# A change to a kernel

A Trainium2 kernel in raw Bass. Each change is traced through the code before it is run; then its result is given, and at the end why.

## The inputs

From the reference program:

~~~python
D_MODEL = 1024
BATCH = 1
SEQ = 128
DEPTH = 2
DEC_BATCH = 1
DEC_SEQ = 256
PAST_LEN = 128
GRID_W = 64
N_MIXERS = 2
N_DIFF = (DEPTH + 1) // 2
N_MLA = DEPTH // 2
N_MOD = 9
D_FF = 2816
DIFF_HEADS = 8
DIFF_HD = 64
DIFF_VD = 2 * DIFF_HD
MLA_HEADS = 16
MLA_NOPE = 64
MLA_ROPE = 32
MLA_QK = MLA_NOPE + MLA_ROPE
MLA_VD = 64
Q_RANK = 768
KV_RANK = 256
ROPE_THETA = 10000.0
EPS = 1e-6
Q_BLOCK = 128
DIFF_SCALE = DIFF_HD ** -0.5
MLA_SCALE = MLA_QK ** -0.5
kernel_name = "diffmla_macaron_adaln_prefix_step"
~~~

The reference program's inputs, by name, type and shape:

~~~text
x_prompt: float32 [1, 128, 1024]
x_sample: float32 [1, 256, 1024]
c: float32 [1, 1024]
cache_diff_k: float32 [1, 1, 128, 8, 2, 64]
cache_diff_v: float32 [1, 1, 128, 8, 128]
cache_mla_ckv: float32 [1, 1, 128, 256]
cache_mla_kpe: float32 [1, 1, 128, 32]
c_ctx: float32 [1024]
w_mod: float32 [2, 1024, 9216]
b_mod: float32 [2, 9216]
norm_g: float32 [2, 3, 1024]
ffn_w_in: float32 [2, 2, 1024, 5632]
ffn_w_out: float32 [2, 2, 2816, 1024]
diff_w_qkv: float32 [1, 1024, 3072]
diff_q_norm: float32 [1, 64]
diff_k_norm: float32 [1, 64]
diff_lambda: float32 [1, 4, 64]
diff_subln: float32 [1, 128]
diff_w_o: float32 [1, 1024, 1024]
mla_w_down: float32 [1, 1024, 1056]
mla_q_a_norm: float32 [1, 768]
mla_kv_a_norm: float32 [1, 256]
mla_w_q_up: float32 [1, 768, 1536]
mla_w_kv_up: float32 [1, 256, 2048]
mla_q_norm: float32 [1, 96]
mla_k_norm: float32 [1, 96]
mla_w_o: float32 [1, 1024, 1024]
~~~

## The kernel

This version passes the check below. Parts that the changes do not touch are left out, as marked.

~~~python
import math
from contextlib import ExitStack
import concourse.bass as bass
from concourse import mybir
import numpy as np
F32 = mybir.dt.float32
F32R = mybir.dt.float32r
ALU = mybir.AluOpType
ACT = mybir.ActivationFunctionType
AX = mybir.AxisListType
D = 1024
FF = 2816
P = 128
KD = D // P
KF = FF // P
T = 384
# ... lines 17 to 20 left out
NB = T // P
EPS = 1e-6
# ... lines 23 to 69 left out
def build_step(nc, d, o):
    ctx = ExitStack()
    with ctx:
        def sem(name):
            return ctx.enter_context(nc.semaphore(name))
# ... lines 75 to 92 left out
        sqacc = sb("sqacc", [P, T])
        square = sb("square", [P, T])
        wshift = sb("wshift", [P, 2, 4])
        var = sb("var", [P, NB])
        rstd = sb("rstd", [P, NB])
        std = sb("std", [P, NB])
# ... lines 99 to 103 left out
        ones = sb("ones", [P, P])
        ident = sb("ident", [P, P])
        epsc = sb("epsc", [P, 1])
        nhalf = sb("nhalf", [P, 8])
# ... lines 108 to 126 left out
        cond = sb("cond", [P, 2, D], where=early)
        ffn = ExitStack()
        wm = sb("wm", [P, WM_SLOTS, D], where=ffn)
        mod_prod = sb("mod_prod", [P, D], where=ffn)
# ... lines 131 to 141 left out
        with ExitStack() as part:
            v_all = sb("v_all", [P, 4, D], where=part)
            dqT = sb("dqT", [P, DIFF_HEADS, T], where=part)
            dkT = sb("dkT", [P, DIFF_HEADS, 4 * P], where=part)
            with ExitStack() as part2:
                qn = sb("qn", [P, NB, D], where=part2)
                kn = sb("kn", [P, 4, D], where=part2)
# ... lines 149 to 164 left out
        with ExitStack() as part:
            mv_all = sb("mv_all", [P, 4, D], where=part)
# ... lines 167 to 189 left out
        cn = mkT_flat[:, 0:NB * D].rearrange("p (b c) -> p b c", b=NB)
        cks = mkT_flat[:, NB * D:NB * (D + KV_RANK)].rearrange("p (b c) -> p b c", b=NB)
# ... lines 192 to 200 left out
        squares_all = wm[:].rearrange("p a b -> p (a b)")[:, 0:KD * T].rearrange("p (k t) -> p k t", k=KD)
# ... lines 202 to 205 left out
        ps = ctx.enter_context(nc.psum_tensor("ps", [P, 8, ROW], F32))
# ... lines 207 to 217 left out
        panel_used = sem("panel_used")
        wmf_loaded = [sem(f"wmf_loaded{i}") for i in range(KD)]
        condT_in = sem("condT_in")
        condT_zero = sem("condT_zero")
        condT_ready = sem("condT_ready")
        pick_ready = sem("pick_ready")
        zeros_ready = sem("zeros_ready")
        x_half_in = sem("x_half_in")
        rows_ready = sem("rows_ready")
        rows_copied = sem("rows_copied")
        first_mods = sem("first_mods")
        wm_loaded = [sem(f"wm_loaded{i}") for i in range(WM_SLOTS)]
        pool_consts = sem("pool_consts")
        dve_consts = sem("dve_consts")
        cond_ready = sem("cond_ready")
        out_ready = sem("out_ready")
        x_squared = sem("x_squared")
        x_done = sem("x_done")
# ... lines 236 to 243 stand in the diff
        half_hi = sem("half_hi")
        half_lo = sem("half_lo")
        raw_used = sem("raw_used")
        blk_tmp = sem("blk_tmp")
        blk_full = sem("blk_full")
        blk_hi = sem("blk_hi")
        blk_lo = sem("blk_lo")
        bc_ready = sem("bc_ready")
        h_tmp = sem("h_tmp")
        h_lat = sem("h_lat")
        h_ctx = sem("h_ctx")
        h_ctx_act = sem("h_ctx_act")
        h_hi_done = sem("h_hi_done")
        h_lo_done = sem("h_lo_done")
        gains = sem("gains")
        shift_ready = sem("shift_ready")
        xg_hi_done = sem("xg_hi_done")
        xg_lo_done = sem("xg_lo_done")
# ... lines 262 to 333 left out
                     "qup": "w_qup", "kvup": "w_kvup"}[name]]
            if name == "qup":
                return arr[4 * i:4 * i + 4]
            if name == "kvup":
                return arr[3 * i + (0 if i == 0 else -2):]
            return arr[i] if name in ("in", "out", "wo") else arr
        norms = [("in", 0), ("qkv", 0), ("in", 1), ("in", 2), ("down", 0), ("in", 3)]
        ffns = [("in", i) for i in range(4)]
        residuals = [("out", 0), ("wo", 0), ("out", 1), ("out", 2), ("wo", 1), ("out", 3)]
        DEFER = {2: 0, 3: 1, 5: 2}
        SUMS_AFTER = {2: 3, 3: 2, 5: 2}
        ROOT_COPY = {0: 1, 2: 2, 3: 3, 5: 4}
        PLAIN = {1: 0, 4: 1}
        HALF = 1024
        RAW = 2
        HALF_NO = {n: i for i, n in enumerate((0, 1, 2, PHASE["out", 0][0] + 2 * KD + 1, PHASE["wo", 0][0] + 1,
                                               PHASE["wo", 0][0] + 3, PHASE["in", 1][0] + 3, PHASE["in", 2][0] + 3,
                                               PHASE["out", 2][0] + 2 * KD + 1, PHASE["wo", 1][0],
# ... lines 352 to 357 stand in the diff
                on_act = k % 2 == 0 if n in DEFER else n in PLAIN and k == 1
                CTX_COUNT[n, k] = (on_act, 1 + sum(1 for a, _ in CTX_COUNT.values() if a == on_act))
        def context_done(n, k):
            on_act, count = CTX_COUNT[n, k]
            return (h_ctx_act if on_act else h_ctx), count
        def first_bank(k):
            return 6 if k % 2 else 2
        def rows_bank(k):
            return 3 if k % 2 else 7
        def xg_of(n):
            return (hx_hi, hx_lo) if n == 3 else (xg_hi, xg_lo)
        def xg_val(n, k):
            return KD * DEFER[n] + k + 1
        def temp(n, k):
            return hn[:, k % 3, :] if n in DEFER else hf[:, k % 4, :]
        def bank_pair(m):
            return (0, 4, 2)[m % 3]
        RES_BASE = {ph: KD * n for n, ph in enumerate(residuals)}
# ... lines 376 to 412 left out
        def ddst(t):
            if t < 6:
                return dqT[:, 4 * (t // 3):4 * (t // 3) + 4, (t % 3) * P:(t % 3 + 1) * P]
            g, slot = divmod(t - 6, 4)
            return dkT[:, 4 * g:4 * g + 4, slot * P:(slot + 1) * P]
        PIECES = (((0, 0, (0, 1, 2)), (2, 3 * P, (3,))), ((1, 0, (0, 1, 2)),))
        def pieces(u):
            return PIECES[u % 2]
        def sums(u, c):
            return drs[:, (u // 2) % 4, c, 0::2] if u % 2 == 0 else drs[:, (u // 2) % 4, c, 1:2]
        def exps_upto(u, per):
            return per * (3 * (u // 2) + (2 if u % 2 == 0 else 3))
        def mla_head(u):
            return 2 * (u // 4) + u % 2
        def mla_pieces(u):
            return PIECES[(u // 2) % 2]
        def mla_exps(u):
            return 6 * (u // 4) + (2, 4, 5, 6)[u % 4]
# ... lines 431 to 437 stand in the diff
            return 16 * (q // WM_SLOTS + 1)
        block = ctx.enter_context(nc.Block())
        @block.sync
        def _(sp):
            def load(n, name, i, at):
                slot, width = n % SLOTS, PHASE[name, i][2]
                if n >= SLOTS:
                    sp.wait_ge(panel_used, n - SLOTS + 1)
                sp.dma_start(w_raw[:, slot, 0:width], src_of(name, i)[at]).then_inc(w_loaded[slot], 16)
            def load_mod(q):
                j = q - FIRST_MODS
                if j >= WM_SLOTS:
                    sp.wait_ge(mod_step, 2 * (j - WM_SLOTS + 1))
                sp.dma_start(wm[:, j % WM_SLOTS, :], d["w_mod"][j]).then_inc(wm_loaded[j % WM_SLOTS], 16)
            sp.dma_start(cond_raw, d["condT"]).then_inc(condT_in, 16)
            sp.dma_start(x[:, 0:KD // 2, :], d["xT"][:, 0:KD // 2, :]).then_inc(x_half_in, 16)
            sp.dma_start(x[:, KD // 2:KD, :], d["xT"][:, KD // 2:KD, :]).then_inc(x_in, 16)
            for k in range(KD):
# ... lines 456 to 462 left out
            sp.wait_ge(ss_ready, 1)
# ... lines 464 to 477 left out
            assert asked == MODS
            for k in range(0, KD - 2, 2):
                sp.wait_ge(x_done, RES_BASE["out", 3] + k + 2)
                sp.dma_start(o["yT"][k:k + 2].rearrange("k p t -> p k t"), x[:, k:k + 2, :]).then_inc(y_done, 16)
            sp.wait_ge(x_done, RES_BASE["out", 3] + KD - 1)
            sp.dma_start(o["yT"][KD - 2], x[:, KD - 2, :]).then_inc(y_done, 16)
            sp.wait_ge(x_last, 1)
            sp.dma_start(o["yT"][KD - 1][:, LAT], x[:, KD - 1, LAT]).then_inc(y_done, 16)
            sp.wait_ge(x_done, RES_BASE["out", 3] + KD)
            sp.dma_start(o["yT"][KD - 1][:, CTX], x[:, KD - 1, CTX]).then_inc(y_done, 16)
            sp.wait_ge(y_done, 16 * (KD // 2 + 2))
        @block.gpsimd
        def _(pool):
            nc.gpsimd.memset(condT, 0.0).then_inc(condT_zero, 1)
            nc.gpsimd.memset(ident[:], 0.0).then_inc(pool_consts, 1)
            nc.gpsimd.memset(ones[:], 1.0).then_inc(pool_consts, 1)
            pool.wait_ge(pool_consts, 2)
# ... lines 495 to 502 stand in the diff
                                        ALU.pow).then_inc(orin_ready, 1)
                pool.wait_ge(orin_ready, h + 1)
                if h >= 2:
                    pool.wait_ge(oT_ready, h - 1)
                nc.gpsimd.tensor_tensor(onrm[:, h % 2], oraw[:, h % 2],
                                        orin[:, h % 2, :].unsqueeze(2).to_broadcast([P, NB, DIFF_VD]),
                                        ALU.mult).then_inc(on_done, 1)
        @block.scalar
        def _(act):
            def high(n):
                name, i, width = PANEL[n]
                slot = n % SLOTS
                act.wait_ge(w_loaded[slot], 16 * (n // SLOTS + 1))
                if n >= SLOTS:
                    act.wait_ge(panel_used, n - SLOTS + 1)
                nc.scalar.activation(w_hi[:, slot, 0:width], w_raw[:, slot, 0:width], ACT.Copy).then_inc(w_hi_done, 1)
            def high_of(name, i, k):
                high(PHASE[name, i][0] + k)
            def high_half(n, half):
                slot = n % SLOTS
                act.wait_ge(w_loaded[slot], 16 * (n // SLOTS + 1))
                if n >= SLOTS:
                    act.wait_ge(panel_used, n - SLOTS + 1)
                cols = half_cols(n, half)
                nc.scalar.activation(w_hi[:, slot, cols], w_raw[:, slot, cols], ACT.Copy).then_inc(
# ... lines 528 to 534 stand in the diff
                act.wait_ge(h_tmp, lat_val(n, k))
                if n == 0:
                    act.wait_ge(gains, 2 * k + 2)
                nc.scalar.activation(temp(n, k)[:, LAT], temp(n, k)[:, LAT], ACT.Identity, bias=shift,
                                     scale=gm).then_inc(h_lat, 1)
            def contexts(n, k, gm, shift):
                act.wait_ge(h_tmp, lat_val(n, k))
                nc.scalar.activation(temp(n, k)[:, CTX], temp(n, k)[:, CTX], ACT.Identity, bias=shift,
                                     scale=gm).then_inc(h_ctx_act, 1)
            def h_high(n, k):
                act.wait_ge(h_lat, lat_val(n, k))
                act.wait_ge(*context_done(n, k))
                nc.scalar.activation(h_hi[:, k, :], temp(n, k), ACT.Copy).then_inc(h_hi_done, 1)
            def norm(n, layer, part):
                shift = 72 * layer + 24 * part
                i = PLAIN[n]
                root(n)
                for b in range(NB):
                    blk = slice(b * P, (b + 1) * P)
                    c = 1 if b < 2 else 0
                    act.wait_ge(blk_tmp, NB * i + b + 1)
                    nc.scalar.activation(h_hi[:, 0, blk], temp(n, 0)[:, blk], ACT.Identity,
                                         bias=modc[:, shift, c:c + 1], scale=gmul[:, 0, c:c + 1]).then_inc(blk_hi, 1)
                for k in range(1, KD):
                    latents(n, k, gmul[:, k, 1:2], modc[:, shift + k, 1:2])
                    if k == 1:
                        contexts(n, k, gmul[:, k, 0:1], modc[:, shift + k, 0:1])
                    h_high(n, k)
                    if k == (5 if n == 1 else KD - 1):
                        high_of(*norms[n], 2)
            def first_norm():
# ... lines 566 to 571 stand in the diff
                    elif k == KD // 2:
                        act.wait_ge(x_in, 16)
                    nc.scalar.activation(squares_all[:, k, :], x[:, k, :], ACT.Square).then_inc(x_squared, 1)
                def copied(k):
                    act.wait_ge(rows_ready, k + 1)
                    if k >= 2:
                        act.wait_ge(first_mods, k - 1)
                    nc.scalar.activation(rowm[:, k % 2, :], ps[:, rows_bank(k), 0:2 * P],
                                         ACT.Copy).then_inc(rows_copied, 1)
                def normed(k):
                    latents(0, k, gmul[:, k, 1:2], modc[:, k, 1:2])
# ... lines 583 to 594 stand in the diff
                copied(2)
                h_high(0, 1)
                to_tile(2)
                h_high(0, 2)
                high_half(1, 0)
                high_half(1, 1)
                for k in range(3, KD):
# ... lines 602 to 607 stand in the diff
                act.wait_ge(shift_ready, 2 * DEFER[n] + 1)
                for s, seg in SEGS:
                    ins = nc.scalar.activation(xg_of(n)[0][:, k, seg], x[:, k, seg], ACT.Copy, scale=gmul[:, k, s:s + 1])
                ins.then_inc(xg_hi_done, 1)
            def late_norm(f, n, layer, part):
                shift = 72 * layer + 24 * part
# ... lines 614 to 620 stand in the diff
                    latents(n, k, gmul[:, k, 1:2], modc[:, shift + k, 1:2])
                    if k % 2 == 0:
                        contexts(n, k, gmul[:, k, 0:1], modc[:, shift + k, 0:1])
                    if n == 3:
                        if k < KD - 1:
                            act.wait_ge(xg_used, k + 1)
                        else:
                            act.wait_ge(panel_used, base + 2)
                    h_high(n, k)
                    if k == 3 or k == 5:
                        high_half(base + 3, k // 4)
                for m in range(2):
                    act.wait_ge(scaled_out, 2 * DEFER[n] + m + 1)
                    for s, seg in SEGS:
                        ins = nc.scalar.activation(sg[:, m, seg], sg[:, m, seg], ACT.Silu, bias=wshift[:, m, s:s + 1])
                    ins.then_inc(silu_done, 1)
                for m in range(2):
                    act.wait_ge(prod_ready, KF * f + m + 1)
                    nc.scalar.activation(g_hi[:, m, :], prod[:, m, :], ACT.Copy).then_inc(g_hi_done, 1)
            def squares(rb, k):
                act.wait_ge(x_done, rb + k + 1)
                if k > 1:
                    act.wait_ge(sq_added, adds(rb // KD + 1, k - 1))
                nc.scalar.activation(square[:] if k else sqacc[:], x[:, k, :], ACT.Square).then_inc(x_squared, 1)
            def ffn_in(f, start=0):
                base = PHASE["in", f][0]
                for m in range(start, KF):
                    if m > 0:
                        high(base + m + 2)
                    act.wait_ge(panel_used, base + m + 1)
                    nc.scalar.activation(sg[:, m % 2, :], ps[:, bank_pair(m), 0:T], ACT.Silu).then_inc(silu_done, 1)
                    act.wait_ge(prod_ready, KF * f + m + 1)
                    nc.scalar.activation(g_hi[:, m, :], prod[:, m % 2, :], ACT.Copy).then_inc(g_hi_done, 1)
            def ffn_out(f, late=None):
                base = PHASE["out", f][0]
                if f < 3:
                    nc.scalar.activation(var[:], var[:], ACT.Sqrt)
                for j in range(2 * KD):
                    if base + j + 2 < PANELS and j < 2 * KD - 1:
                        high(base + j + 2)
                    if j == 2 * KD - 1 and f in (0, 2):
                        high_half(base + j + 2, 0)
                    if j % 2 and f < 3:
                        squares(RES_BASE["out", f], j // 2)
                        if late:
                            xg_high(late, j // 2)
                if f == 1:
                    high(base + 2 * KD + 1)
                elif f < 3:
                    high_half(base + 2 * KD + 1, 1)
            def wo(l, late):
                base = PHASE["wo", l][0]
                nc.scalar.activation(var[:], var[:], ACT.Sqrt)
                for j in range(4):
                    if 0 < j < 3 and (l or j == 2):
                        high(base + j + 2)
                    for k in (2 * j, 2 * j + 1):
                        if l == 0 and j == 1:
                            high_half(base + 3, k - 2)
                        squares(RES_BASE["wo", l], k)
                        xg_high(late, k)
                        if k == 6:
                            high(base + j + 2)
            def diff():
                U = 2 * DIFF_HEADS
                base = PHASE["qkv", 0][0]
                def exps(u):
                    act.wait_ge(nm_ready, u + 1)
                    for j, (qb, at, slots) in enumerate(pieces(u)):
                        cols = slice(at, at + len(slots) * P)
                        for c in range(2):
                            n = 2 * j + c
                            nc.scalar.activation(e[:, u % 3, c, cols], ps[:, 2 * (u % 2) + c, cols], ACT.Exp,
                                                 bias=nm[:, u % 3, n:n + 1],
# ... lines 695 to 701 left out
                def head_roots(c):
                    act.wait_ge(red_done, c + 1)
                    nc.scalar.activation(rms[:, 0:24], ssq[:, 0:24], ACT.Sqrt, bias=epsc[:, 0:1],
# ... lines 705 to 727 left out
                act.wait_ge(dve_consts, 1)
# ... lines 729 to 788 left out
            def mla():
# ... lines 790 to 803 left out
                def q_roots(c):
# ... lines 805 to 807 left out
                    for b in range(NB):
                        ins = nc.scalar.activation(rms[:, 4 * b:4 * b + 4], ssq[:, 4 * b:4 * b + 4], ACT.Sqrt,
# ... lines 810 to 821 left out
                def key_roots(half):
                    act.wait_ge(mred_done, 5 + half)
                    nc.scalar.activation(rms[:, 0:32], ssq[:, 0:32], ACT.Sqrt, bias=epsc[:, 0:1],
# ... lines 825 to 853 left out
                nc.scalar.activation(cn[:, 2, 2 * DOWN:D], ps[:, 2, 0:D - 2 * DOWN], ACT.Copy).then_inc(cn_done, 1)
                nc.scalar.activation(cn[:, 0:2, 2 * DOWN:D], ps[:, 6:8, 0:D - 2 * DOWN], ACT.Copy).then_inc(cn_done, 1)
# ... lines 856 to 861 left out
                nc.scalar.activation(kvstd[:], dss[:, :, 2], ACT.Sqrt, bias=epsc[:, 0:1],
# ... lines 863 to 945 left out
            nc.scalar.activation(cond[:], cond[:], ACT.Silu).then_inc(cond_ready, 1)
# ... lines 947 to 975 left out
        def _(v):
            nc.vector.memset(hn[:, 0, :], 0.0).then_inc(zeros_ready, 1)
            nc.vector.memset(epsc[:], EPS).then_inc(dve_consts, 1)
            nc.vector.memset(nhalf[:], -0.5).then_inc(dve_consts, 1)
# ... lines 980 to 987 left out
            def low_half(n, half):
                slot = n % SLOTS
                cols = half_cols(n, half)
                if half:
                    v.wait_ge(w_hi_done, n + 1)
                else:
                    v.wait_ge(half_hi, HALF_NO[n] + 1)
                nc.vector.tensor_tensor(w_lo[:, slot, cols], w_raw[:, slot, cols],
                                        w_hi[:, slot, cols].bitcast(F32), ALU.subtract).then_inc(
                                            w_lo_done if half else half_lo, 1)
# ... lines 998 to 1011 left out
            gain_count = [0]
            def gain(ins):
                gain_count[0] += 1
                ins.then_inc(gains, 1)
                v.wait_ge(gains, gain_count[0])
            def one_plus_scale(layer, part, ks):
                scale = 72 * layer + 24 * part + 8
                gain(nc.vector.scalar_tensor_tensor(gmul[:, ks], modc[:, scale + ks.start:scale + ks.stop, :], 1.0,
                                                    norm_g[:, 3 * layer + part, ks], ALU.add, ALU.mult))
            def norm_gains(layer, part):
                shift = 72 * layer + 24 * part
                v.wait_ge(mod_step, 2 * (shift + 16 - FIRST_MODS))
                gain(nc.vector.tensor_tensor(modc[:, shift:shift + 16, :], modc[:, shift:shift + 16, :],
                                             bmod[:, shift:shift + 16, :], ALU.add))
                one_plus_scale(layer, part, slice(0, KD))
            def residual_gains(layer, part, factor):
                gate = 72 * layer + 24 * part + 16
                v.wait_ge(mod_step, 2 * (gate + 8 - FIRST_MODS))
# ... lines 1030 to 1049 stand in the diff
                nc.vector.tensor_scalar(temp(n, k)[:, CTX], temp(n, k)[:, CTX], gmul[:, k, 0:1],
                                        modc[:, shift + k, 0:1], ALU.mult, ALU.add).then_inc(h_ctx, 1)
            def h_low(n, k):
                v.wait_ge(h_hi_done, lat_val(n, k))
                nc.vector.tensor_tensor(h_lo[:, k, :], temp(n, k), h_hi[:, k, :].bitcast(F32),
                                        ALU.subtract).then_inc(h_lo_done, 1)
            def first_norm():
# ... lines 1057 to 1081 stand in the diff
                scaled(0, 2)
                h_low(0, 0)
                scaled(0, 3)
                gains_of(2)
                context(0, 2, 0)
                h_low(0, 1)
                h_low(0, 2)
                low_half(1, 0)
                low_half(1, 1)
                for k in range(3, KD):
                    gains_of(k)
                    context(0, k, 0)
                    if k + 1 < KD:
                        if k - 3 < RAW:
                            v.wait_ge(raw_used, k - 2)
                        scaled(0, k + 1)
                    h_low(0, k)
                low_half(2, 0)
                low_half(2, 1)
            def norm(n, layer, part):
                shift = 72 * layer + 24 * part
                i = PLAIN[n]
                def rows(b):
                    return slice(b * P, (b + 1) * P)
                def block_scaled(b):
                    if b == 0:
                        v.wait_ge(bc_first, i + 1)
                    else:
                        v.wait_ge(bc_ready, n + 1)
                    src = ps[:, 3, 0:P] if b == 0 else ps[:, 6, rows(b)]
                    nc.vector.tensor_tensor(temp(n, 0)[:, rows(b)], x[:, 0, rows(b)], src, ALU.mult).then_inc(blk_tmp, 1)
                def block_full(b):
                    c = 1 if b < 2 else 0
                    v.wait_ge(blk_tmp, NB * i + b + 1)
                    nc.vector.tensor_scalar(temp(n, 3)[:, rows(b)], temp(n, 0)[:, rows(b)], gmul[:, 0, c:c + 1],
                                            modc[:, shift, c:c + 1], ALU.mult, ALU.add).then_inc(blk_full, 1)
# ... lines 1118 to 1122 left out
                reciprocal(n)
# ... lines 1124 to 1128 left out
                scaled(n, 1)
# ... lines 1130 to 1133 left out
                for k in range(2, KD):
                    scaled(n, k)
                    h_low(n, k - 1)
                    context(n, k, shift)
                    if k == 3:
                        low_half(PHASE[norms[n]][0] + 1, 1)
# ... lines 1140 to 1158 left out
            def scale_out(f, n, m):
# ... lines 1160 to 1163 left out
                nc.vector.tensor_tensor(sg[:, m, :], ps[:, bank, 0:T], sqacc[:], ALU.mult)
                nc.vector.tensor_tensor(prod[:, m, :], ps[:, bank + 1, 0:T], sqacc[:], ALU.mult).then_inc(scaled_out, 1)
            def late_norm(f, n, layer, part):
# ... lines 1167 to 1169 left out
                for k in range(KD):
                    scaled(n, k)
# ... lines 1172 to 1177 left out
                    elif k == 5:
                        low_half(base + 3, 0)
                h_low(n, KD - 1)
                low_half(base + 3, 1)
                scale_out(f, n, 1)
                for m in range(2):
                    v.wait_ge(silu_done, KF * f + m + 1)
                    for s, seg in SEGS:
                        ins = nc.vector.scalar_tensor_tensor(prod[:, m, seg], prod[:, m, seg],
                                                             wshift[:, m, 2 + s:3 + s], sg[:, m, seg],
                                                             ALU.add, ALU.mult)
# ... lines 1189 to 1193 left out
            def add_square(rb, k):
                v.wait_ge(x_squared, KD + rb + k + 1)
                if k > 1:
                    v.wait_ge(sq_added, adds(rb // KD + 1, k - 1))
                nc.vector.tensor_tensor(sqacc[:], sqacc[:], square[:], ALU.add).then_inc(sq_added, 1)
            def update(k, bank, final=False):
                for s, seg in reversed(SEGS):
                    ins = nc.vector.scalar_tensor_tensor(x[:, k, seg], ps[:, bank, seg], gres[:, k, s:s + 1],
                                                         x[:, k, seg], ALU.mult, ALU.add)
# ... lines 1203 to 1222 left out
            def ffn_out(f, layer, part, after, late=None):
# ... lines 1224 to 1243 left out
                if late:
                    add_square(rb, KD - 1)
                    xg_low(late, KD - 1)
                    reciprocal(late)
                    low(base + 2 * KD + 1)
                elif after:
                    low_half(base + 2 * KD + 1, 0)
            def wo(l, after, late):
# ... lines 1252 to 1255 left out
                if l == 0:
# ... lines 1257 to 1265 left out
                    low_half(base + 3, 0)
                    add_square(rb, 2)
                    xg_low(late, 2)
                    low_half(base + 3, 1)
# ... lines 1270 to 1285 left out
                reciprocal(late)
# ... lines 1287 to 1292 left out
            def rope(X, groups, half, off, blk):
# ... lines 1294 to 1305 left out
                step(nc.vector.tensor_tensor(X, a1, b1, ALU.add))
            def diff():
                step(nc.vector.tensor_scalar(gq[:, 0, :], gq[:, 0, :], DIFF_SCALE, None, ALU.mult))
                step(nc.vector.tensor_scalar(subg[:], subg[:], 1.0 - LAM_INIT, None, ALU.mult))
                for c in range(4):
# ... lines 1311 to 1314 left out
                    nc.vector.tensor_reduce(ssq[:, 0:24].rearrange("p (b g) -> p b g", b=NB),
                                            sq3[:].rearrange("p b (g e) -> p b g e", g=8), AX.X,
                                            ALU.add).then_inc(red_done, 1)
                    v.wait_ge(rms_done, c + 1)
                    step(nc.vector.reciprocal(rinv[:, 0:24], rms[:, 0:24]))
# ... lines 1320 to 1341 left out
                step(nc.vector.tensor_scalar(neglam[:, 0:1], neglam[:, 1:2], -LAM_INIT, None, ALU.add))
# ... lines 1343 to 1350 left out
                def mix(u):
                    n = len(pieces(u))
                    v.wait_ge(exp_done, exps_upto(u, 2))
                    step(nc.vector.reciprocal(ri[:, u % 3, 0:n], sums(u, 1)))
# ... lines 1355 to 1358 left out
                    for j, (qb, at, slots) in enumerate(pieces(u)):
                        cols = slice(at, at + len(slots) * P)
                        ins = nc.vector.scalar_tensor_tensor(a[:, u % 2, cols], e[:, u % 3, 1, cols],
                                                             ri2[:, u % 3, j:j + 1], e[:, u % 3, 0, cols], ALU.mult,
                                                             ALU.add)
# ... lines 1364 to 1372 left out
                def out_variance(h):
                    step(nc.vector.scalar_tensor_tensor(esq[:, h % 2, :], drs[:, h % 4, 0, :], EPS, drs[:, h % 4, 0, :], ALU.mult,
                                                        ALU.mult))
                    v.wait_ge(osq_done, 3 * h + 3)
                    nc.vector.scalar_tensor_tensor(ovar[:, h % 2, :], oss[:, h % 2, :], 1.0 / DIFF_VD, esq[:, h % 2, :], ALU.mult,
                                                   ALU.add).then_inc(ovar_ready, 1)
# ... lines 1379 to 1387 left out
                for u in range(U + 3):
# ... lines 1389 to 1394 left out
                    if u == 8:
                        low_half(PHASE["wo", 0][0] + 1, 0)
                    elif u == 13:
                        low_half(PHASE["wo", 0][0] + 1, 1)
# ... lines 1399 to 1408 left out
            def square_latent(n):
                lo, hi = ((0, DOWN), (DOWN, Q_RANK), (Q_RANK, D))[n]
# ... lines 1411 to 1419 left out
            def rope_heads(t4):
# ... lines 1421 to 1433 left out
                return nc.vector.tensor_tensor(X, a1, b1, ALU.add)
            def mla():
# ... lines 1436 to 1448 left out
                def q_sums(c):
                    v.wait_ge(msq_done, c + 1)
                    nc.vector.tensor_reduce(ssq[:, 0:12].rearrange("p (b g) -> p b g", b=NB),
                                            msq3[:, :, 0:T].rearrange("p b (g e) -> p b g e", g=4), AX.X,
                                            ALU.add).then_inc(mred_done, 1)
                def q_scaled(c):
                    b0 = 3 * (c % 2)
                    v.wait_ge(mrms_done, c + 1)
                    step(nc.vector.reciprocal(rinv[:, 0:12], rms[:, 0:12]))
# ... lines 1458 to 1470 left out
                def key_sums(half):
                    v.wait_ge(msq_done, 5 + half)
                    step(nc.vector.tensor_reduce(ssq[:, 0:32].rearrange("p (b g) -> p b g", b=4),
                                                 msq4.rearrange("p b (g e) -> p b g e", g=8), AX.X, ALU.add))
                    s4 = ssq[:, 0:32].rearrange("p (b g) -> p b g", b=4)
                    nc.vector.tensor_tensor(s4, s4, kpss[:].unsqueeze(2).to_broadcast([P, 4, 8]),
                                            ALU.add).then_inc(mred_done, 1)
                def key_inverse(half):
                    v.wait_ge(mrms_done, 5 + half)
                    step(nc.vector.reciprocal(rinv[:, 0:32], rms[:, 0:32]))
# ... lines 1481 to 1508 left out
                nc.vector.tensor_copy(kpe[:, 3, :], ps[:, 2, D - 2 * DOWN:DOWN]).then_inc(kpe_ready, 1)
                v.wait_ge(cn_done, 4)
                nc.vector.tensor_copy(kpe[:, 1:3, :], ps[:, 6:8, D - 2 * DOWN:DOWN]).then_inc(kpe_ready, 1)
                square_latent(1)
                square_latent(2)
                step(nc.vector.tensor_tensor(dtot[:], dss[:, :, 0], dss[:, :, 1], ALU.add))
                nc.vector.tensor_scalar(qeps[:], dtot[:], EPS / Q_RANK, EPS * EPS, ALU.mult,
                                        ALU.add).then_inc(qeps_ready, 1)
# ... lines 1517 to 1520 left out
                step(nc.vector.reciprocal(kvr[:], kvstd[:]))
                nc.vector.tensor_tensor(cks, cn[:, :, Q_RANK:D], kvr[:].unsqueeze(2).to_broadcast([P, NB, KV_RANK]),
# ... lines 1523 to 1537 left out
                step(nc.vector.tensor_reduce(kpss[:], kps[:], AX.X, ALU.add))
# ... lines 1539 to 1573 left out
                def scale(u):
                    n = len(mla_pieces(u))
                    v.wait_ge(mexp_done, mla_exps(u))
                    step(nc.vector.reciprocal(ri[:, u % 4, 0:n], rs[:, u % 4, 0:n]))
# ... lines 1578 to 1588 left out
                for u in range(U + 6):
# ... lines 1590 to 1595 left out
                    elif u == 3:
                        low_half(PHASE["wo", 1][0], 0)
                    elif u == 9:
                        low_half(PHASE["wo", 1][0], 1)
# ... lines 1600 to 1618 left out
            nc.vector.tensor_reduce(lams[:], lamt, AX.X, ALU.add).then_inc(lam_step, 1)
# ... lines 1620 to 1622 left out
            wo(0, (0, 2), 2)
            late_norm(1, 2, 0, 2)
            ffn_in(1, 2)
            ffn_out(1, 0, 2, (1, 0), 3)
            late_norm(2, 3, 1, 0)
            ffn_in(2, 2)
            ffn_out(2, 1, 0, (1, 1))
            norm(4, 1, 1)
            mla()
            wo(1, (1, 2), 5)
            late_norm(3, 5, 1, 2)
            ffn_in(3, 2)
            ffn_out(3, 1, 2, None)
        @block.tensor
        def _(pe):
            def mm3(out, l_hi, l_lo, r_hi, r_lo, first, last):
                nc.tensor.matmul(out, l_hi, r_hi, start=first, stop=False)
                nc.tensor.matmul(out, l_hi, r_lo, start=False, stop=False)
# ... lines 1641 to 1653 stand in the diff
                    pe.wait_ge(x_squared, KD * (n + 1))
                    for b in range(NB):
                        mm = nc.tensor.matmul(ps[:, 4 + b, T:T + 1], square[:, b * P:(b + 1) * P], ones[:, 0:1],
# ... lines 1657 to 1666 stand in the diff
                for b in range(NB):
                    mm = nc.tensor.matmul(ps[:, 6, b * P:(b + 1) * P], rstd[:, b:b + 1].to_broadcast([P, P]),
                                          ident[:], start=True, stop=True)
                mm.then_inc(bc_ready, 1)
            def fill(count):
                for _ in range(count):
                    nc.tensor.matmul(ps[:, 2, 0:P], ident[:], ones[:], start=True, stop=True)
            def warm(count):
                for _ in range(count):
                    nc.tensor.matmul(ps[:, 2, 0:2 * DEPTH * 72], ident[:], bmod[:].rearrange("p a c -> p (a c)"),
                                     start=True, stop=True)
            def norm(n):
                pe.wait_ge(small_in, 32)
                sum_squares(n)
                warm(1)
                fill(1)
                broadcast(n)
                warm(1)
            def w_tile(slot, t, n=P):
                return w_hi[:, slot, t * n:(t + 1) * n], w_lo[:, slot, t * n:(t + 1) * n]
            def ffn_in(f, n):
# ... lines 1688 to 1699 left out
                if n in DEFER:
                    pe.wait_ge(w_lo_done, base + 1)
                    for k in range(KD):
                        pe.wait_ge(xg_lo_done, xg_val(n, k))
                        mm = early(0, k)
                        if k == SUMS_AFTER[n]:
                            sum_squares(n)
                        elif k == SUMS_AFTER[n] + 1:
                            broadcast(n)
# ... lines 1709 to 1715 left out
                else:
# ... lines 1717 to 1726 left out
                    def mod_columns(k):
                        pe.wait_ge(rows_copied, k + 1)
                        if k == 1:
                            pe.wait_ge(rb_ready, ROOT_COPY[0])
# ... lines 1731 to 1736 left out
                    def plain(m, k, half):
                        if half == 0:
                            pe.wait_ge(h_lat, lat_val(n, k))
# ... lines 1740 to 1742 left out
                        t = KD * half + k
                        mm = nc.tensor.matmul(ps[:, bank_pair(m) + half, 0:T], w_raw[:, m, t * P:(t + 1) * P],
                                              temp(n, k), start=k == 0, stop=False)
                        if m == 1 and half:
                            mm.then_inc(raw_used, 1)
                    def tile(m, k, half):
                        if m == 0 and half == 0:
                            pe.wait_ge(h_lo_done, h_val(n, k))
                        if k == RAW:
                            if half:
                                pe.wait_ge(w_lo_done, m + 1)
                            else:
                                pe.wait_ge(half_lo, HALF_NO[m] + 1)
                        mm = mm3(ps[:, bank_pair(m) + half, 0:T], *w_tile(m, KD * half + k), h_hi[:, k, :],
                                 h_lo[:, k, :], False, k == KD - 1)
                        if half and k == KD - 1:
                            mm.then_inc(panel_used, 1)
                    def zeros(count):
# ... lines 1761 to 1774 stand in the diff
                    mod_columns(1)
                    plain(0, 0, 1)
                    mod_rows(2)
                    plain(0, 1, 0)
                    mod_columns(2)
                    plain(0, 1, 1)
                    plain(1, 0, 0)
                    plain(1, 0, 1)
                    plain(1, 1, 0)
                    mod_rows(3)
                    plain(1, 1, 1)
                    mod_columns(3)
                    tile(0, 2, 0)
                    tile(0, 2, 1)
                    tile(1, 2, 0)
                    tile(1, 2, 1)
                    mod_rows(4)
                    tile(0, 3, 0)
# ... lines 1793 to 1875 left out
            def project(n, kh, per, width, hk, banks, first, last, waits=None, fresh=None, beside=None):
                for kk in range(per):
# ... lines 1878 to 1882 left out
                    for blk in range(NB):
                        out, cols = ps[:, banks[blk], 0:width], slice(blk * P, (blk + 1) * P)
                        if fresh is not None and k == 0:
                            at = NB * PLAIN[fresh] + blk + 1
# ... lines 1887 to 2277 left out
def rope_table():
    out = np.zeros((2, 2, P, 64 + ROPE), np.float32)
# ... lines 2280 to 2292 left out
def kernel(x_prompt, x_sample, c, cache_diff_k, cache_diff_v, cache_mla_ckv, cache_mla_kpe, c_ctx,
# ... lines 2294 to 2305 left out
    arrays = {
        "xT": tokens.reshape(T, KD, P).transpose(2, 1, 0),
        "cond": every(np.stack([A(c_ctx), A(c)[0]]), 2, D),
        "b_mod": np.broadcast_to(A(b_mod).reshape(DEPTH * 72, P).T[:, :, None], (P, DEPTH * 72, 2)),
        "norm_g": np.broadcast_to(A(norm_g).reshape(6, KD, P).transpose(2, 0, 1)[..., None], (P, 6, KD, 2)),
        "condT": np.stack([A(c_ctx).reshape(D), A(c)[0].reshape(D)]).reshape(2, KD, P).transpose(2, 1, 0),
        "w_mod_first": A(w_mod)[0][:, 0:2 * D].reshape(KD, P, 2, KD, P).transpose(3, 1, 0, 2, 4).reshape(KD, P, KD, 2 * P),
        "w_mod": A(w_mod).reshape(DEPTH, D, 72, P).transpose(0, 2, 3, 1).reshape(MODS, P, D)[FIRST_MODS:],
# ... lines 2314 to 2329 left out
        "cache_k": A(cache_diff_k)[0, 0].reshape(P, D),
        "cache_v": A(cache_diff_v)[0, 0].reshape(P, D),
# ... lines 2332 to 2335 left out
    outs = {"yT": (KD, P, T), "new_k": (P, D), "new_v": (P, D), "new_ckvT": (2, P, P), "new_kpe": (P, ROPE)}
# ... lines 2337 to 2342 left out
    y = r["yT"].reshape(D, T).T
# ... lines 2344 to 2346 left out
~~~

## The check

Each version is built for the chip and then run in the instruction-level simulator with its race detector on. The run must end, and the outputs must be finite and agree with the reference within bounds. A version can fail by a data race, a semaphore race, a deadlock, NaN or inf, wrong values, a read of memory that it has not written, or a refusal by the build. The simulator fills memory that was never written with NaN and refuses most reads of bytes that still belong to an earlier tile.

## Change 1, to the kernel above

~~~diff
--- before.py
+++ after.py
@@ -236,8 +236,6 @@
         sq_added = sem("sq_added")
         mod_step = sem("mod_step")
         ss_ready = sem("ss_ready")
-        var_ready = sem("var_ready")
-        rstd_ready = sem("rstd_ready")
         std_ready = sem("std_ready")
         root_ready = sem("root_ready")
         bc_first = sem("bc_first")
@@ -352,6 +350,9 @@
                                                PHASE["in", 3][0] + 3))}
         def half_cols(n, half):
             return slice(HALF * half + (RAW * P if n < 2 else 0), min(HALF * half + HALF, PANEL[n][2]))
+        SUM_BANK = {0: 4, 1: 4, 4: 4}
+        ROOT_PS = 2
+        SUMS_LATE = 2
         CTX_COUNT = {}
         for n in range(6):
             for k in range(1 if n in PLAIN else 0, KD):
@@ -431,7 +432,7 @@
         def lat_val(n, k):
             return KD * n + k + 1 - sum(1 for p in PLAIN if p <= n)
         def adds(n, k):
-            return KD - 1 + sum(KD - 2 if p in PLAIN else KD - 1 for p in range(1, n)) + k
+            return KD - 1 - SUMS_LATE + sum(KD - 2 if p in PLAIN else KD - 1 for p in range(1, n)) + k
         def h_val(n, k):
             return lat_val(n, k)
         def wm_loads(q):
@@ -495,8 +496,6 @@
             nc.gpsimd.affine_select(out=ident[:], in_=ident[:], compare_op=ALU.not_equal, fill=1.0, base=0,
                                     pattern=[[-1, P]], channel_multiplier=1).then_inc(pool_consts, 1)
             pool.wait_ge(dve_consts, 2)
-            pool.wait_ge(var_ready, 1)
-            nc.gpsimd.tensor_tensor(rstd[:], var[:], nhalf[:, 0:NB], ALU.pow).then_inc(rstd_ready, 1)
             for h in range(DIFF_HEADS):
                 pool.wait_ge(ovar_ready, h + 1)
                 nc.gpsimd.tensor_tensor(orin[:, h % 2, :], ovar[:, h % 2, :], nhalf[:, 0:NB],
@@ -528,7 +527,7 @@
                     w_hi_done if half else half_hi, 1)
             def root(n):
                 act.wait_ge(ss_ready, n + 1)
-                ss = ps[:, 4:4 + NB, T] if n in PLAIN else ps[:, 6, T:T + NB]
+                ss = ps[:, SUM_BANK[n]:SUM_BANK[n] + NB, T] if n in SUM_BANK else ps[:, 6, T:T + NB]
                 nc.scalar.activation(std[:], ss, ACT.Sqrt, bias=epsc[:, 0:1],
                                      scale=1.0 / D).then_inc(std_ready, 1)
             def latents(n, k, gm, shift):
@@ -566,6 +565,8 @@
                 act.wait_ge(condT_in, 16)
                 act.wait_ge(condT_zero, 1)
                 nc.scalar.activation(condT[:, :, 0:2], cond_raw, ACT.Silu).then_inc(condT_ready, 1)
+                act.wait_ge(dve_consts, 1)
+                nc.scalar.activation(std[:, 0:1], epsc[:, 0:1], ACT.Sqrt)
                 for k in range(KD):
                     if k == 0:
                         act.wait_ge(x_half_in, 16)
@@ -583,12 +584,13 @@
                     h_high(0, k)
                 def to_tile(k):
                     latents(0, k, gmul[:, k, 1:2], modc[:, k, 1:2])
+                root(0)
                 copied(0)
                 high_half(0, 0)
+                to_tile(0)
                 high_half(0, 1)
-                act.wait_ge(bc_ready, 1)
+                act.wait_ge(h_tmp, lat_val(0, ROOT_PS - 1))
                 nc.scalar.activation(sqacc[:], ps[:, 6, 0:T], ACT.Copy).then_inc(rb_ready, 1)
-                to_tile(0)
                 copied(1)
                 to_tile(1)
                 h_high(0, 0)
@@ -602,6 +604,7 @@
                     copied(k)
                     to_tile(k)
                     h_high(0, k)
+                nc.scalar.activation(var[:], std[:], ACT.Silu)
                 high_half(2, 0)
                 high_half(2, 1)
             def xg_high(n, k):
@@ -614,7 +617,7 @@
                 base = PHASE["in", f][0]
                 root(n)
                 high(base + 2)
-                nc.scalar.activation(var[:], var[:], ACT.Silu)
+                nc.scalar.activation(var[:], std[:], ACT.Silu)
                 act.wait_ge(bc_ready, n + 1)
                 nc.scalar.activation(sqacc[:], ps[:, 6, 0:T], ACT.Copy).then_inc(rb_ready, 1)
                 for k in range(KD):
@@ -1030,20 +1033,19 @@
                 gain(nc.vector.tensor_tensor(modc[:, gate:gate + 8, :], modc[:, gate:gate + 8, :],
                                              bmod[:, gate:gate + 8, :], ALU.add))
                 gain(nc.vector.tensor_scalar(gres[:], modc[:, gate:gate + 8, :], factor, None, ALU.mult))
-            def invert(n):
-                v.wait_ge(ss_ready, n + 1)
-                nc.vector.tensor_scalar(var[:], ps[:, 6, T:T + NB], 1.0 / D, EPS, ALU.mult, ALU.add).then_inc(var_ready, 1)
             def reciprocal(n):
-                v.wait_ge(std_ready, n)
+                v.wait_ge(std_ready, n + 1)
                 nc.vector.reciprocal(rstd[:], std[:]).then_inc(root_ready, 1)
             def scaled(n, k):
-                if n in ROOT_COPY:
-                    if k == 0:
+                if n in ROOT_COPY and (n or k >= ROOT_PS):
+                    if k == (0 if n else ROOT_PS):
                         v.wait_ge(rb_ready, ROOT_COPY[n])
                     elif n and k >= 3:
                         v.wait_ge(h_lo_done, h_val(n, k - 3))
                     nc.vector.tensor_tensor(temp(n, k), x[:, k, :], sqacc[:], ALU.mult).then_inc(h_tmp, 1)
                     return
+                if n == 0 and k == 0:
+                    v.wait_ge(bc_ready, 1)
                 nc.vector.tensor_tensor(temp(n, k), x[:, k, :], ps[:, 6, 0:T], ALU.mult).then_inc(h_tmp, 1)
             def context(n, k, shift):
                 v.wait_ge(h_tmp, lat_val(n, k))
@@ -1057,25 +1059,25 @@
                 v.wait_ge(pool_consts, 3)
                 nc.vector.tensor_reduce(pick, ident[:].rearrange("p (g c) -> p c g", g=4)[:, 0:2, :], AX.X,
                                         ALU.add).then_inc(pick_ready, 1)
-                for k in range(1, KD):
+                for k in range(1, KD - SUMS_LATE):
                     v.wait_ge(x_squared, k + 1)
                     if k > 1:
                         v.wait_ge(sq_added, k - 1)
                     nc.vector.tensor_tensor(sqacc[:], squares_all[:, 0, :] if k == 1 else sqacc[:],
                                             squares_all[:, k, :], ALU.add).then_inc(sq_added, 1)
                 v.wait_ge(small_in, 32)
-                invert(0)
+                reciprocal(0)
                 def gains_of(k):
                     v.wait_ge(first_mods, k + 1)
                     gain(nc.vector.tensor_tensor(modc[:, k:k + KD + 1:KD, :],
                                                  ps[:, first_bank(k), 0:4].rearrange("p (s c) -> p s c", s=2),
                                                  bmod[:, k:k + KD + 1:KD, :], ALU.add))
                     one_plus_scale(0, 0, slice(k, k + 1))
+                scaled(0, 0)
                 gains_of(0)
-                low_half(0, 0)
-                scaled(0, 0)
                 context(0, 0, 0)
                 scaled(0, 1)
+                low_half(0, 0)
                 low_half(0, 1)
                 gains_of(1)
                 context(0, 1, 0)
@@ -1641,13 +1643,18 @@
                 return nc.tensor.matmul(out, l_lo, r_hi, start=False, stop=last)
             def sum_squares(n):
                 if n == 0:
-                    pe.wait_ge(sq_added, KD - 1)
+                    for k in range(KD - SUMS_LATE, KD):
+                        pe.wait_ge(x_squared, k + 1)
+                        for b in range(NB):
+                            nc.tensor.matmul(ps[:, SUM_BANK[0] + b, T:T + 1], squares_all[:, k, b * P:(b + 1) * P],
+                                             ones[:, 0:1], start=k == KD - SUMS_LATE, stop=False)
+                    pe.wait_ge(sq_added, KD - 1 - SUMS_LATE)
                 else:
                     pe.wait_ge(sq_added, adds(n, KD - 2 if n in PLAIN else KD - 1))
                 for b in range(NB):
-                    col = T + (0 if n in PLAIN else b)
-                    out = ps[:, 4 + b if n in PLAIN else 6, col:col + 1]
-                    mm = nc.tensor.matmul(out, sqacc[:, b * P:(b + 1) * P], ones[:, 0:1], start=True, stop=n not in PLAIN)
+                    out = ps[:, SUM_BANK[n] + b, T:T + 1] if n in SUM_BANK else ps[:, 6, T + b:T + b + 1]
+                    mm = nc.tensor.matmul(out, sqacc[:, b * P:(b + 1) * P], ones[:, 0:1], start=n != 0,
+                                          stop=n not in PLAIN)
                 if n in PLAIN:
                     warm(1)
                     fill(1)
@@ -1657,10 +1664,7 @@
                                               start=False, stop=True)
                 mm.then_inc(ss_ready, 1)
             def broadcast(n):
-                if n == 0:
-                    pe.wait_ge(rstd_ready, 1)
-                else:
-                    pe.wait_ge(root_ready, n)
+                pe.wait_ge(root_ready, n + 1)
                 if n in PLAIN:
                     nc.tensor.matmul(ps[:, 3, 0:P], rstd[:, 0:1].to_broadcast([P, P]), ident[:], start=True,
                                      stop=True).then_inc(bc_first, 1)
@@ -1761,14 +1765,13 @@
                         for _ in range(count):
                             nc.tensor.matmul(ps[:, 4, 0:T], hn[:, 0, 0:P], hn[:, 0, :], start=True, stop=True)
                     pe.wait_ge(zeros_ready, 1)
-                    zeros(9)
+                    zeros(8)
                     pe.wait_ge(condT_ready, 1)
                     pe.wait_ge(pick_ready, 1)
+                    sum_squares(0)
                     mod_rows(0)
-                    sum_squares(0)
+                    broadcast(0)
                     mod_columns(0)
-                    zeros(1)
-                    broadcast(0)
                     zeros(1)
                     mod_rows(1)
                     plain(0, 0, 0)
~~~

### Trace

1. The diff, hunk by hunk.
 - Semaphores `var_ready` and `rstd_ready` go.
 - `SUM_BANK = {0: 4, 1: 4, 4: 4}`, `ROOT_PS = 2`, `SUMS_LATE = 2` are added.
 - `adds` drops by 2 for every n.
 - Pool loses the `var_ready` wait and the pow into `rstd`.
 - `root` reads `SUM_BANK[n]` banks or bank 6.
 - Scalar `first_norm`: a `dve_consts` wait and a Sqrt into `std[:, 0:1]`; `root(0)` is called; `to_tile(0)` moves up; the `sqacc` copy waits on `h_tmp`; a Silu into `var` follows the loop.
 - `late_norm`: the Silu reads `std`.
 - Vector: `invert` goes; `reciprocal` waits n+1; `scaled(0, 0..1)` reads PSUM bank 6; six squares are added instead of eight; orders move.
 - PE: `sum_squares(0)` accumulates squares 6 and 7 in banks 4..6 column 384; `broadcast` waits `root_ready` n+1; `zeros` changes; `sum_squares(0)` precedes `mod_rows(0)`.

2. Counts of `std_ready` and `root_ready`. Formerly `root` ran for n = 1..5, each incrementing once, and `reciprocal(n)` waited n. Now `root(0)` adds one, so norm n brings `std_ready` to n+1. `reciprocal(n)` waits n+1 and brings `root_ready` to n+1; `broadcast` waits n+1. For n = 0: 1, 1, 1. For n = 5: 6, 6, 6. These agree.

3. Counts of `sq_added`. The vector loop `range(1, KD - SUMS_LATE)` is k = 1..5: five increments. `adds(1, k)` was 7 + k and is 5 + k, so `sum_squares(0)` waits 7 - 2 = 5. Later norms use `adds` throughout, in `squares`, `add_square` and `sum_squares`. `x_squared` still gets eight increments, hence `KD * (n + 1)` and `KD + rb + k + 1` stay. Closed.

4. Does `sum_squares(0)` accumulate correctly? For k = 6 the matmuls write `ps[:, 4 + b, 384:385]` with start true, b = 0..2, banks 4, 5, 6. For k = 7 start is false, then `sqacc` is added with `start=n != 0` false, `stop=n not in PLAIN` true for n = 0. Each group has its own bank, and no other start in banks 4..6 falls between. The earlier `zeros(8)` wrote `ps[:, 4, 0:T]`, columns 0..383, closed by stop. It clears nothing later. The sum is squares 0..5 plus 6 plus 7. Correct.

5. For n = 4 and 1, `start=True` holds as before and banks 4 + b are as before; for 2, 3, 5 bank 6 column T + b as before. Unaltered.

6. `root(0)` reads `ps[:, 4:7, T]` after `ss_ready` 1. Does PE write banks 4, 5 or 6 at that time? After `sum_squares(0)` come `mod_rows(0)` into `rows_bank(0) = 7`, then `broadcast(0)`, which waits `root_ready` 1, set after `std_ready`, set by the root's completion. `broadcast` writes bank 6 columns 0..383 with start. Then `mod_columns(0)` in bank 2, `zeros(1)` in bank 4, all after the root in time. The broadcast's start in bank 6 clears bits, and column 384 there was already read. Closed.

7. Does bank 4 hold something needed later? `bank_pair(1) = 4` for `plain(1, 0, 0)`, banks 4 and 5, with start at k == 0. That follows `zeros(1)` on the same queue. Closed. The scalar read at `root` is long done.

8. Could `mod_rows(0)` before `broadcast(0)` deadlock? PE: `sum_squares(0)` waits squares 7, 8 and five adds. Scalar: squares, then `root(0)` waits `ss_ready` 1, then `copied(0)` waits `rows_ready` 1, from `mod_rows(0)`. Vector: adds, `small_in`, `reciprocal(0)` waits `std_ready` 1. PE `mod_rows(0)` waits for weights and perhaps `condT_ready`, `pick_ready`. Vector signals `pick_ready` before its adds, needing `pool_consts` 3. Pool reaches it without vector. PE broadcast then waits `root_ready` 1. No cycle. The SP waits `ss_ready` 1 and then loads further; `mod_rows(0)` needs only the weights loaded ahead of that wait, as `sum_squares(0)` formerly stood after it. The new order raises `ss_ready` earlier, which helps. `squares_all` lies in `wm`, though: the SP wait on `ss_ready` 1 precedes loads into `wm`. PE's reads of `squares_all` k = 6, 7 precede the final matmul in issue order, and matmuls complete in program order, so `ss_ready` 1 covers them. Vector's reads of 0..5 are covered by `sq_added` 5. Closed.

9. Vector after broadcast. `scaled(0, 0)`: waits `bc_ready` 1, reads bank 6, h_tmp 1. `gains_of(0)`: `first_mods` 1 from `mod_columns(0)`, which needs `rows_copied` 1: scalar `copied(0)` stands right after `root(0)`. `context(0, 0, 0)`; `scaled(0, 1)` reads bank 6 again, h_tmp 2; then `low_half(0, 0)`. Scalar: `high_half(0, 0)`, `to_tile(0)` waits h_tmp 1 and `gains` 2, `high_half(0, 1)`, waits `h_tmp >= lat_val(0, 1)` = 2, copies bank 6 to `sqacc`. `low_half(0, 0)` waits `half_hi` 1, which scalar gives before `to_tile(0)`. No cycle.

10. Bank 6 collisions: vector reads bank 6 for `scaled(0, 0)` and `(0, 1)`; the scalar copy starts after h_tmp 2, both complete. `gains_of(1)` reads bank `first_bank(1) = 6`, columns 0..3, and `mod_columns(1)` writes bank 6. PE waits `if k == 1: pe.wait_ge(rb_ready, ROOT_COPY[0])`, 1, after the copy. This still orders `scaled(0, 1)` since the copy waited for h_tmp 2. But PE order: `mod_columns(1)` needs `rows_copied` 2, from `copied(1)` after the copy; `mod_rows(1)` in bank 3 before it. No cycle.

11. `sqacc` overwrite: the scalar copy into `sqacc` must follow PE's read and vector's adds. It follows h_tmp 2, itself after `bc_ready`, after `root_ready`, after `ss_ready`. Closed. `scaled(0, 2)` waits `rb_ready` 1; k >= 3 follow on the same queue. Its write is `temp(0, k) = hf[:, k % 4]`, or `hn` when n in DEFER; n = 0 uses `hf`. `scaled(0, 2)` follows `context(0, 1, 0)`; `hf` reuse at `scaled(0, 4)` keeps `raw_used`. Unchanged.

12. Does `temp(0, 0)` conflict between `to_tile(0)` and `context(0, 0, 0)`? LAT and CTX columns are disjoint. `context` waits h_tmp 1.

13. The dummy Sqrt writes `std[:, 0:1]` and `root(0)` then writes `std[:]`, both scalar. Is a write after write on one engine a race? Scalar is a strict FIFO and between them stand eight Squares plus `ss_ready`, which depends on `x_squared` 8, increments later in that queue. The dummy read `epsc`, whose memset is first in `dve_consts`; the wait is for 1, and the increments are epsc first, nhalf second on the same vector queue. Value 1 can be met only by the first if order of completion holds; the existing `act.wait_ge(dve_consts, 1)` line does the same in `diff`, and vector is FIFO. Closed. `root(0)` reads `epsc` too.

14. `nc.scalar.activation(var[:], std[:], ACT.Silu)` after the loop reads `std`, written by `root(0)` on the same engine; completion is implied by `std_ready`, but does scalar observe it? Later waits: `h_tmp` 1 arises from `bc_ready`, from `root_ready`, from `std_ready`. Ordered transitively. `var` is now only a dummy: in `ffn_out(f)` `var` is read with Sqrt, written first by this Silu. For the late norms, `activation(var[:], std[:], Silu)` follows `root(n)` with `high(base + 2)` between: a scalar read of `std` just written, with no wait on `std_ready`.

15. Is that a race? `root(n)` writes `std` and increments `std_ready`; two instructions later the Silu reads `std`. `high(base + 2)` waits on `w_loaded` and `panel_used`, neither tied to `std`. The Trainium skill's vector page measures a same-engine read-after-write with no semaphore as unsafe, stale without an intervening op, and names a ScalarE accumulator output among its cases; an intervening op removes it in measurement. Formerly the Silu read `var` in place; its last write was an earlier Sqrt with no semaphore either: `activation(var[:], var[:], ACT.Sqrt)`, then waits on `x_done` and others not derived from `var`. That in-place `var` chain passes the detector without a semaphore, many instructions apart. Also `x` style scalar chains such as `latents` then `h_high` use `h_lat` explicitly.

16. Does the `var` chain settle it? In the base, `var`'s Sqrt in `ffn_out` then Silu in `late_norm` is separated by waits on `ss_ready`, which descends from `x_squared` increments issued later on scalar; in-order completion on a FIFO would order the earlier Sqrt. For the new `std` read, only `high(base + 2)` intervenes: its waits `w_loaded` and `panel_used` concern `n - SLOTS + 1` panels, fulfilled earlier. So nothing orders the `std` write's completion before the Silu's read. The same engine's pipeline is the only order, and the written code elsewhere guards such pairs (`v.wait_ge(gains, gain_count[0])`, `step(...)`, `pool.wait_ge(pool_consts, 2)`). An unguarded read of fresh `std` is precisely this pattern, at n = 2, 3, 5.

17. Other places: `rstd` is rewritten by `reciprocal(n)` after PE's previous broadcast, chained by `bc_ready`. `std` rewritten by `root(n)` after vector's earlier reciprocal, chained through `root_ready`. The write of `var` is used only as a table warmer, so no value reaches an output.

18. Weighing: sums, counts, banks and order of waits close. The `std` read in `late_norm` remains: a scalar read-after-write without a semaphore, certain on every schedule if same-engine pairs are tracked. The forecast is a data race on `std`.

Verdict before the run: it fails with a data race (chance of passing: 30 in 100).

### Result

The version failed with a data race.

~~~text
RaceCondition: Single-core race (core 0)
READ(std) without proper synchronization with prior op WRITE(std) which is Activation instruction #336, but this READ is only synchronized with Activation instructions through #333.
Prior Instruction I-1477 : ACT Activation wait:S[ss_ready]>=3 out=[dt.float32@std_set:[[3, 128], [1, 3]]] in=[dt.float32@ps_set+3456:[[4096, 128], [1, 3]], dt.float32@epsc_set:[[1, 128], [1, 1]], 0.0009765625, 0] func=ActivationFunctionType.Sqrt  update:S[std_ready]++1
Current Instruction I-1481 : ACT Activation out=[dt.float32@var_set:[[3, 128], [1, 3]]] in=[dt.float32@std_set:[[3, 128], [1, 3]], 0, 1, 0] func=ActivationFunctionType.Silu 
~~~

## Trying a fix

Step 16 found this fault. I-1477, waiting `ss_ready` >= 3, is `root(2)`, whose write of `std` is Activation #336; the `late_norm` Silu, I-1481, is synchronized only through #333. It needs `std_ready` at n + 1, which also covers n = 3 and 5.

~~~diff
--- before.py
+++ after.py
@@ -618,4 +618,5 @@
                 root(n)
                 high(base + 2)
+                act.wait_ge(std_ready, n + 1)
                 nc.scalar.activation(var[:], std[:], ACT.Silu)
                 act.wait_ge(bc_ready, n + 1)
~~~

`root(n)` runs once per norm, so its own increment brings `std_ready` to n + 1 on completion, and the wait behind it depends on no other engine: no cycle arises. The later increment is issued after the wait. The first norm's Silu is already ordered through `root_ready`, `bc_ready` and `h_tmp`. The remaining risk is a fault in the later norms or in the values, which the early stop hid; the counts 2 to 6 close. Chance of passing: 88 in 100.

The patched version passed the check.

The run confirms that `act.wait_ge(std_ready, n + 1)` is enough for the Silu in `late_norm` and that no fault lay hidden behind it in the simulator; the patched version was not run on a chip. The patch cures the fault. Moving the Silu below the `bc_ready` wait would also order it; no run tested that.

## Why change 1 failed

The message shows that a same-engine pair is tracked: a later read on the scalar engine needs a wait that covers the write's completion, or an explicit drain between them. Before the change the Silu read `var` in place, whose latest write was covered by the `ss_ready` wait in `root(n)`.

On a chip the outputs would not suffer: the printed lines that read `var` are only dummy activations, so a stale `std` reaches no result. Whether the read would really be stale behind the intervening instruction is not run.

The trace in hindsight. The trace's verdict was right. Steps 14 to 16 decided it: the Silu in `late_norm` reads fresh `std` behind waits that do not cover the write, and the message confirms it for n = 2. One sentence of step 15 is false: it says that the old `var` chain passes the detector without a semaphore. The `ss_ready` wait covers that chain's Sqrt, as step 16 goes on to say.

Steps 8 and 10 lean on left-out lines for `mod_rows` and `mod_columns`. The patched version, which keeps those orders, settles the doubts about deadlock and bank 6 in the simulator only.

To carry over. When an instruction is given a new source, check that its engine has passed a wait that implies the completion of that source's latest write, directly or through a chain of semaphores (or, for its own write, an explicit drain), even when the write is by the same engine a few instructions earlier.
